# A change to a kernel

A Trainium2 kernel in raw Bass. Each change is traced through the code before it is run; then its result is given, and at the end why.

## The inputs

From the reference program:

~~~python
D_MODEL = 2048
BATCH = 1
SEQ = 256
DEPTH = 2
PLE_DIM = 256
N_MIXERS = 2
RET_HEADS = 8
RET_QK_DIM = D_MODEL // RET_HEADS
RET_V_DIM = 2 * D_MODEL // RET_HEADS
RET_PROJ = 2 * RET_HEADS * RET_QK_DIM + 2 * RET_HEADS * RET_V_DIM
RET_CHUNK = 128
ROPE_BASE = 10000.0
POOL_WIDTH = 2 * D_MODEL
POOL_WINDOWS = (2, 4, 8, 16)
POOL_GROUPS = len(POOL_WINDOWS)
POOL_GROUP_DIM = POOL_WIDTH // POOL_GROUPS
N_RET_LAYERS = (DEPTH + 1) // 2
N_POOL_LAYERS = DEPTH // 2
NORM_EPS = 1e-6
GN_EPS = 1e-5
kernel_name = "retnet_pool_interleaved_hybrid"
_drawn_inputs = setup_inputs
def setup_inputs(seed: int = 0) -> dict:
    key = jax.random.key(seed)
    ks = jax.random.split(key, 16)
    nrm = jax.random.normal
    f32 = jnp.float32
    x = nrm(ks[0], (BATCH, SEQ, D_MODEL), f32)
    p = nrm(ks[1], (DEPTH, BATCH, SEQ, PLE_DIM), f32)
    ret_norm = 1.0 + 0.02 * nrm(ks[2], (N_RET_LAYERS, D_MODEL), f32)
    ret_w_in = nrm(ks[3], (N_RET_LAYERS, D_MODEL, RET_PROJ), f32) * D_MODEL ** -0.5
    ret_w_out = nrm(ks[4], (N_RET_LAYERS, RET_HEADS * RET_V_DIM, D_MODEL), f32) * (RET_HEADS * RET_V_DIM) ** -0.5
    pool_norm = 1.0 + 0.02 * nrm(ks[5], (N_POOL_LAYERS, D_MODEL), f32)
    pool_w_in = nrm(ks[6], (N_POOL_LAYERS, D_MODEL, 2 * POOL_WIDTH), f32) * D_MODEL ** -0.5
    pool_w_group = nrm(ks[7], (N_POOL_LAYERS, POOL_GROUPS, POOL_GROUP_DIM, POOL_GROUP_DIM), f32) * POOL_GROUP_DIM ** -0.5
    pool_scale = 1.0 + 0.1 * nrm(ks[8], (N_POOL_LAYERS, POOL_WIDTH), f32)
    pool_w_out = nrm(ks[9], (N_POOL_LAYERS, POOL_WIDTH, D_MODEL), f32) * POOL_WIDTH ** -0.5
    ple_norm = 1.0 + 0.02 * nrm(ks[10], (DEPTH, D_MODEL), f32)
    ple_w_gate = nrm(ks[11], (DEPTH, D_MODEL, D_MODEL), f32) * D_MODEL ** -0.5
    ple_w_proj = nrm(ks[12], (DEPTH, PLE_DIM, D_MODEL), f32) * PLE_DIM ** -0.5
    final_norm = 1.0 + 0.02 * nrm(ks[13], (D_MODEL,), f32)
    return {"x": x, "p": p, "ret_norm": ret_norm, "ret_w_in": ret_w_in, "ret_w_out": ret_w_out,
            "pool_norm": pool_norm, "pool_w_in": pool_w_in, "pool_w_group": pool_w_group,
            "pool_scale": pool_scale, "pool_w_out": pool_w_out, "ple_norm": ple_norm,
            "ple_w_gate": ple_w_gate, "ple_w_proj": ple_w_proj, "final_norm": final_norm}
def setup_inputs(seed=0):
    import zlib
    import numpy as np
    out = dict(_drawn_inputs(seed))
    spreads = {}
    factors = {'ret_norm': 2.847, 'pool_norm': 5.36, 'ple_norm': 50.847, 'final_norm': 7.686}
    for name, (base, spread) in spreads.items():
        noise = np.random.default_rng([zlib.crc32(name.encode()), seed]).standard_normal(out[name].shape)
        drawn = base * np.exp(spread * noise) if base else spread * noise
        out[name] = __import__('jax').numpy.asarray(drawn.astype(out[name].dtype))
    for name, factor in factors.items():
        out[name] = (out[name] * factor).astype(out[name].dtype)
    return out
~~~

## The kernel

This version passes the check below. Parts that the changes do not touch are left out, as marked.

~~~python
from contextlib import ExitStack
import concourse.bass as bass
from concourse import mybir
F32 = mybir.dt.float32
F32R = mybir.dt.float32r
I32 = mybir.dt.int32
U16 = mybir.dt.uint16
ALU = mybir.AluOpType
ACT = mybir.ActivationFunctionType
AX = mybir.AxisListType
P = 128
D = 2048
TT = 2
SEQ = TT * P
COL = 512
NC = D // COL
KD = D // P
HEADS = 8
DK = D // HEADS
WINDOWS = (2, 4, 8, 16)
GROUPS = len(WINDOWS)
GDIM = 2 * D // GROUPS
KG = GDIM // P
KP = 2
NORM_EPS = 1e-6
GN_EPS = 1e-5
UNIT = 2
PIECE = 4
RING = 4
RAW = 4
KD_U = KD // UNIT
RO_U = COL // P // UNIT
PO_U = KG // UNIT
HEAD_U = 3 * KD_U + NC * RO_U
GROUP_U = 4 * KD_U + 2 * PO_U + NC * PO_U
EMB_U = NC
GATE_U = NC * KD_U
RET0 = 0
RET1 = 3 * KD_U
CLOSE_A = RET1 + (HEADS - 1) * HEAD_U
POOL0 = CLOSE_A + EMB_U + NC * RO_U + GATE_U
POOL1 = POOL0 + 4 * KD_U + 2 * PO_U
CLOSE_B = POOL1 + (GROUPS - 1) * GROUP_U
UNITS = CLOSE_B + EMB_U + NC * PO_U + GATE_U
PIECES = UNITS * UNIT // PIECE
STAGES = 5
MAGIC = 0x5F3759DF
NEWTON = 3
LAST = ((0, 0, COL, "C"), (1, 0, COL, "C"))
RS_STEPS = 3 + 3 * NEWTON
HEAD_STEPS = 3 + RS_STEPS
O_RET = (HEADS - 2) * NC
WARM = 18
PAD = WINDOWS[-1] // 2
WINDOW_STEPS = 5
U_FIRST = (KD_U + 3, 2 * KD_U + 3)
U_LATER = (2 * KD_U - 2, 3 * KD_U - 2)
LANDING = 7
TURNS = 2 * (HEADS - 1)
Z0 = EMB_U + NC * RO_U
Z1 = EMB_U + NC * PO_U
H_TURNS = (tuple((2, c, Z0 + KD_U * (c + 1) + 6, Z0 + KD_U * (c + 1) + (13 if c < 2 else 11)) for c in range(NC - 1)),
           ())
BY_PE = [(1, c) for c in range(NC)] + [(2, c) for c in range(NC - 1, NC)] + [(3, c) for c in range(0, NC)]
POOL_TURNS = TURNS + len(H_TURNS[0])
CLOSE_TURNS = POOL_TURNS + 4 * GROUPS - 2
LATE = 3
LAST_X = 6
FIRST = [(p, k) for k in range(4) for p in "AC"] + [("A", k) for k in range(4, KD_U)] + [("C", k) for k in range(4, KD_U)]
FIRST_X = {FIRST.index(("A", k)): k for k in range(1, KD_U)}
class Steps:
    def __init__(self, eng, sem):
        self.eng, self.sem, self.n, self.base = eng, sem, 0, 0
    def mark(self, ins):
        ins.then_inc(self.sem, 1)
        self.n += 1
    def wait(self):
        self.eng.wait_ge(self.sem, self.base + self.n)
def trunk(nc, stream, first0, first1, x, xT, pT, gains, pool_scale, final_gain, rope, decay, wider, counts, ident, out):
    with ExitStack() as ctx:
        def sb(name, shape, dt):
            return ctx.enter_context(nc.sbuf_tensor(name, shape, dt))
        def sem(name):
            return ctx.enter_context(nc.semaphore(name))
        idn = sb("idn", [P, P], F32)
        gain = sb("gain", [P, STAGES - 1, KD], F32)
        pscale = sb("pscale", [P, GROUPS * KG], F32)
        ssq = sb("ssq", [P, STAGES, TT, NC], F32)
        rs = sb("rs", [P, STAGES, TT], F32)
# ... lines 90 to 98 left out
        LINE = 512
# ... lines 100 to 111 left out
        def turn_buffers(name, a, b, c):
            return (nc.alloc_sbuf_tensor_at("halves" + name, [P, TT, 2, COL], U16, offset=a),
                    nc.alloc_sbuf_tensor_at("halvesT" + name, [P, 2 * COL // P, SEQ], U16, offset=b),
                    nc.alloc_sbuf_tensor_at("words" + name, [P, COL // P, SEQ], F32, offset=c))
        in_emb = turn_buffers("_e", emb0, emb0 + 4096, emb0 + 8192)
        words = in_emb[2]
        pT_hi0 = nc.sbuf_base
        pT_hi = sb("pT_hi", [P, 2, KP, SEQ], F32R)
# ... lines 120 to 124 left out
        ARENA_KB = 48
# ... lines 126 to 128 left out
        def at(name, kb, shape, dt):
            return nc.alloc_sbuf_tensor_at(name, shape, dt, offset=arena0 + kb * 1024)
# ... lines 131 to 142 left out
        first = nc.alloc_sbuf_tensor_at("first", [P, KD + UNIT * (SEQ + COL)], F32, offset=emb0 + 8192)
# ... lines 144 to 146 left out
        def x_cols(k0, k1):
            return slice(k0 * SEQ, k1 * SEQ)
# ... lines 149 to 163 left out
        half_oT = KG // 2 * SEQ * 4
        in_close = (turn_buffers("_r", oT0 + half_oT, oT0 + KG * SEQ * 4 + half_oT, arena0 + 32 * 1024),
                    [turn_buffers(f"_p{i}", halves_at, halvesT_at, sig0) for i, (halves_at, halvesT_at) in enumerate(
                        ((arena0 + 40 * 1024, arena0 + 44 * 1024), (pT_hi0, pT_lo0)))])
        acc = {n: [ctx.enter_context(nc.psum_tensor(f"acc{n}{t}", [P, COL], F32)) for t in range(TT)] for n in "ABC"}
        side = [ctx.enter_context(nc.psum_tensor(f"side{b}", [P, COL], F32)) for b in range(2)]
# ... lines 170 to 246 left out
        def _(sp):
            def x_chunk(c):
                sp.dma_start(h[:, :, c * COL:(c + 1) * COL],
                             x[:, c * COL:(c + 1) * COL].rearrange("(t p) d -> p t d", p=P)).then_inc(x_landed[c], 16)
            def piece(s):
                sp.dma_start(w_raw[:, s, :], stream[s, :, :]).then_inc(w_landed[s], 16)
            sp.dma_start(first[:, 0:KD + SEQ + COL], first0).then_inc(first_landed[0], 16)
            sp.dma_start(w_raw[:, 0, UNIT * COL:], stream[0, :, UNIT * COL:]).then_inc(w_landed[0], 16)
            def xT_part(c):
                cols = x_cols(4 * c, 4 * c + 4)
                sp.dma_start(xT_raw[:, cols], xT[:, cols]).then_inc(xT_landed[c], 16)
            rounds = stream.rearrange("(i s) p n -> i s p n", s=RAW)
            def next_round(i, s):
                sp.wait_ge(lo_ready, i * (2 * RAW) + (2 * s + 2 - 2 * RAW))
                sp.dma_start(w_raw[:, s, :], rounds[i, s, :, :]).then_inc(w_landed[s], 16)
# ... lines 262 to 271 left out
            xT_part(3)
            next_round(1, 1)
            sp.dma_start(ropec[:], rope[0]).then_inc(rope_landed, 16)
            sp.dma_start(ropes[:], rope[1]).then_inc(rope_landed, 16)
            next_round(1, 2)
            next_round(1, 3)
            def transpose_halves(bufs, landing):
                for t in range(TT):
                    sp.dma_start_transpose(bufs[1][:, :, t * P:(t + 1) * P],
                                           bufs[0][:, t, :, :].rearrange("p two n -> p (two n)")).then_inc(landing, 16)
            def pieces(u0, u1, loop, n, turns, bufs):
                for q in range(u0 // 2, u1 // 2):
                    for j, u in enumerate(turns):
                        if u == 2 * q - u0:
                            sp.wait_ge(halves_ready, n + (2 * j + 2))
                            sp.sem_inc(turn_begun, 1)
                            transpose_halves(bufs[j], halvesT_landed if bufs[j] is not in_close[-1][-1] else second_landed)
                    next_round(loop + q // RAW, q % RAW)
            pieces(2 * 2 * RAW, RET1, 0, 0, (), ())
            with sp.Fori(1, HEADS) as hd:
                pieces(RET1, RET1 + HEAD_U, (hd - 1) * (HEAD_U // (2 * RAW)), hd * 4 - 4, (12, 20), [in_emb] * 2)
            pieces(CLOSE_A, POOL0, 0, 2 * TURNS, [H_TURNS[0][c][2] + 8 for c in range(2)], [in_close[0]] * 2)
            pieces(POOL0, POOL1, 0, 2 * TURNS + 4, (H_TURNS[0][2][2] + 8 - (POOL0 - CLOSE_A), 20, 28), [in_close[0], in_emb, in_emb])
            with sp.Fori(1, GROUPS) as g:
                pieces(POOL1, POOL1 + GROUP_U, (g - 1) * (GROUP_U // (2 * RAW)), g * 8 + (2 * POOL_TURNS - 4), (10, 16, 22, 30),
                       [in_emb] * 4)
            pieces(CLOSE_B, UNITS, 0, 2 * CLOSE_TURNS, (), ())
            sp.wait_ge(out_v, 2)
            sp.wait_ge(out_a, 2)
            sp.dma_start(out[0:P, :], emb[:, 0, :]).then_inc(stored, 16)
            sp.wait_ge(out_v, 3)
            sp.wait_ge(out_a, 3)
            sp.dma_start(out[P:, 0:2 * COL], emb[:, 1, 0:2 * COL]).then_inc(stored, 16)
            sp.wait_ge(out_v, 4)
            sp.dma_start(out[P:, 3 * COL:], emb[:, 1, 3 * COL:]).then_inc(stored, 16)
            sp.wait_ge(stored, 4 * 16)
        @block.gpsimd
        def _(pool):
            pool.wait_ge(xT_landed[NC - 1], 16)
            pool.dma_start(idn[:], ident).then_inc(idn_landed, 16)
            pool.dma_start(gain[:], gains).then_inc(gain_landed, 16)
            pool.dma_start(pscale[:], pool_scale).then_inc(pscale_landed, 16)
            pool.wait_ge(rope_landed, 32)
            pool.dma_start(dec[:], decay).then_inc(dec_landed, 16)
            pool.dma_start(p_raw, pT).then_inc(p_landed, 16)
            pool.wait_ge(yT_done, 1)
            pool.dma_start(wide[:], wider).then_inc(inv_landed, 16)
            pool.dma_start(inv[:], counts).then_inc(inv_landed, 16)
# ... lines 320 to 322 left out
        def _(pe):
            def products(t, s, pair, hi, lo, k0, first, last, a=0, n=COL):
                for b in range(UNIT):
                    xh = hi[:, k0 + b, t * P:(t + 1) * P]
                    xl = lo[:, k0 + b, t * P:(t + 1) * P]
                    wh = w_hi[:, s, b * COL + a:b * COL + a + n]
                    wl = w_lo[:, s, b * COL + a:b * COL + a + n]
                    pe.matmul(acc[pair][t][:, 0:n], xh, wh, start=first and b == 0, stop=False)
                    pe.matmul(acc[pair][t][:, 0:n], xh, wl, start=False, stop=False)
                    mm = pe.matmul(acc[pair][t][:, 0:n], xl, wh, start=False, stop=last and b == UNIT - 1)
                return mm
            def unit(u, base, pair, hi, lo, k0, first, last, seg=0):
                pe.wait_ge(lo_ready, base + (u + 1))
                for t in range(TT):
                    mm = products(t, (seg + u) % RING, pair, hi, lo, k0, first, last)
                mm.then_inc(unit_used, 1)
            def transpose4(src, tiles):
                for j in range(4):
                    for t in range(TT):
                        mm = pe.transpose(side[j // 2][:, (j % 2) * SEQ + t * P:(j % 2) * SEQ + (t + 1) * P],
                                          src(t)[:, tiles + j * P:tiles + (j + 1) * P], idn[:])
                return mm
            def h_transposes(stage, c):
                pe.wait_ge(h_ready, NC * (stage - 1) + c + 1)
                i = BY_PE.index((stage, c))
                if i:
                    pe.wait_ge(xT_ready, NC * (BY_PE[i - 1][0] - 1) + BY_PE[i - 1][1] + 1)
                transpose4(lambda t: h[:, t, :], c * COL).then_inc(hT_done, 1)
            def y_transposes(hd):
                pe.wait_ge(y_gated, hd + 1)
                transpose4(lambda t: yn[:, t, :], 0).then_inc(yT_done, 1)
            def qk_transposes(hd):
                pe.wait_ge(qk_ready, hd + 1)
                transpose4(lambda t: qk[:, t, :], 0).then_inc(qkT_done, 1)
            def scores(hd):
                pe.wait_ge(qkT_ready, hd + 1)
                for keys, queries, o in ((slice(0, P), slice(0, SEQ), 0), (slice(P, SEQ), slice(P, SEQ), SEQ)):
                    for j in range(2):
                        st = side[0][:, o:o + queries.stop - queries.start]
                        kh, kl = qkT_hi[:, 2 + j, keys], qkT_lo[:, 2 + j, keys]
                        qh, ql = qkT_hi[:, j, queries], qkT_lo[:, j, queries]
                        pe.matmul(st, kh, qh, start=j == 0, stop=False)
                        pe.matmul(st, kh, ql, start=False, stop=False)
                        mm = pe.matmul(st, kl, qh, start=False, stop=j == 1)
                mm.then_inc(st_done, 1)
            def values(hd):
                pe.wait_ge(pr_ready, hd + 1)
                pe.wait_ge(v_ready, hd + 1)
                for b, cols, t, a, e in ((0, slice(0, P), 0, True, True), (1, slice(P, SEQ), 0, True, False),
                                         (1, slice(SEQ, SEQ + P), 1, False, True)):
                    pe.matmul(side[b][:], pr_hi[:, cols], v_hi[:, t, :], start=a, stop=False)
                    pe.matmul(side[b][:], pr_hi[:, cols], v_lo[:, t, :], start=False, stop=False)
                    mm = pe.matmul(side[b][:], pr_lo[:, cols], v_hi[:, t, :], start=False, stop=e)
                mm.then_inc(y_done, 1)
# ... lines 377 to 392 left out
            def first_head():
                first_units()
                for u, (pair, k) in enumerate(FIRST):
                    if u in FIRST_X:
                        pe.wait_ge(x0_ready, (k + 1) * UNIT)
# ... lines 398 to 434 left out
            def m_transposes(n, c):
                pe.wait_ge(m_ready, n + 1)
                transpose4(lambda t: gm[:, c, t, :], 0).then_inc(mT_done, 1)
            def group(g, base, first, seg):
                o = 0 if first else NC * PO_U
                n2 = g * 2
                if not first:
# ... lines 442 to 454 left out
                if not first:
                    pe.wait_ge(m_ready, n2)
                    pe.wait_ge(mT_ready, n2)
                    for c in range(NC):
# ... lines 459 to 462 left out
                        if c == 3:
                            pe.wait_ge(o_read, g * NC + (O_RET + 1))
                        for k in range(PO_U):
                            unit(2 * KD_U + c * PO_U + k, base, "BACB"[c], oT_hi, oT_lo, k * UNIT, k == 0,
                                 k == PO_U - 1, seg)
                if first:
                    pe.wait_ge(u_ready, n2 + 1)
# ... lines 470 to 480 left out
                pe.wait_ge(pg_ready, n2 + 1)
                for k in range(PO_U):
                    unit(4 * KD_U + o + k, base, "A", dT_hi, dT_lo, k * UNIT, k == 0, k == PO_U - 1, seg)
                if not first:
                    pe.wait_ge(o_read, g * NC + (O_RET + NC))
                for k in range(PO_U):
                    unit(4 * KD_U + PO_U + o + k, base, "B", dT_hi, dT_lo, k * UNIT, k == 0, k == PO_U - 1, seg)
            def close(layer, base, seg, ou):
                for c in range(EMB_U):
                    if c >= 2:
                        pe.wait_ge(e_read, layer * NC + c - 1)
# ... lines 492 to 514 left out
                z0 = layer * NC
                last = EMB_U + NC * ou + GATE_U
                if layer == 1:
                    last -= RING
                for u in range(EMB_U, last):
                    c, k = divmod(u - EMB_U, ou)
                    z, kz = divmod(u - EMB_U - NC * ou, KD_U)
                    if c < NC:
                        if k == 0 and c in (1, 2):
                            pe.wait_ge(e_read, z0 + c + 2)
                        if k == 0 and c == 3:
                            pe.wait_ge(h_ready, h0 + 1)
                        unit(u, base, "BACB"[c], oT_hi, oT_lo, k * UNIT, k == 0, k == ou - 1, seg)
                    else:
                        if kz == 0 and z < 3:
# ... lines 530 to 535 left out
                    for cc in range(NC):
                        if u == EMB_U + ou * (cc + 1) and (2 * layer + 1, cc) in BY_PE:
                            h_transposes(2 * layer + 1, cc)
                        if (2, cc) in BY_PE and cc < NC - 1 and layer == 0 and u == EMB_U + NC * ou + KD_U * (cc + 1) + 1:
                            h_transposes(2, cc)
            pe.wait_ge(zero_ready, 1)
# ... lines 542 to 544 left out
            with pe.Fori(1, HEADS) as hd:
                head(hd, hd * HEAD_U + (RET1 - HEAD_U))
            close(0, CLOSE_A, CLOSE_A % RING, RO_U)
            group(0, POOL0, True, POOL0 % RING)
            with pe.Fori(1, GROUPS) as g:
                group(g, g * GROUP_U + (POOL1 - GROUP_U), False, POOL1 % RING)
            close(1, CLOSE_B, CLOSE_B % RING, PO_U)
            for i, (t, a, n, pair) in enumerate(LAST):
                for k in range(KD_U - RING, KD_U):
                    if i == 0:
                        pe.wait_ge(lo_ready, UNITS - KD_U + k + 1)
                    mm = products(t, (UNITS - KD_U + k) % RING, pair, xb_hi, xb_lo, k * UNIT, False, k == KD_U - 1, a, n)
                mm.then_inc(tile_done, 1)
        @block.scalar
        def _(act):
            def split_hi(u, base, seg, landings):
                r = (seg + u) % (2 * RAW)
                if u % 2 == 0:
                    act.wait_ge(w_landed[r // 2], landings(u))
                if not (isinstance(base, int) and base + u < RING):
                    act.wait_ge(unit_used, base + (u + 1 - RING))
                act.copy(w_hi[:, r % RING, :], w_raw[:, r // 2, (r % 2) * 1024:(r % 2 + 1) * 1024]).then_inc(hi_ready, 1)
            def landed(base):
                return lambda u: ((base + u) // (2 * RAW) + 1) * 16
            def squares(stage, c):
                if stage * NC + c:
                    act.wait_ge(ssq_ready, stage * NC + c)
                if stage == 0:
                    act.wait_ge(x_landed[c], 16)
                for t in range(TT):
                    sq = act.activation(junk[:, t, :], h[:, t, c * COL:(c + 1) * COL],
                                        ACT.Square, accum_out=ssq[:, stage, t, c:c + 1])
                sq.then_inc(ssq_ready, 1)
            def stream_hi(stage, c):
                hi = xb_hi if stage % 2 else xa_hi
                if (stage, c) in BY_PE:
                    act.wait_ge(hT_done, BY_PE.index((stage, c)) + 1)
                for j in range(4):
                    k = 4 * c + j
                    src = side[j // 2][:, (j % 2) * SEQ:(j % 2 + 1) * SEQ]
                    if (stage, c) not in BY_PE:
                        src = (in_close[0] if stage == 2 else in_close[1][0])[2][:, j, :]
                    cp = act.activation(hi[:, k, :], src, ACT.Copy, scale=gain[:, stage, k:k + 1])
                    if j % 2:
                        cp.then_inc(hT_hi, 1)
            def x0_hi_part(k):
                act.wait_ge(xT_landed[k // 4], 16)
                if k == UNIT:
                    act.wait_ge(x0_ready, UNIT)
                act.activation(xa_hi[:, k, :], xT_raw[:, x_cols(k, k + 1)], ACT.Copy, scale=gain0[:, k:k + 1]).then_inc(x0_hi, 1)
            def first_units_hi():
                for u in range(2):
                    for b in range(UNIT):
                        if u == 0:
                            act.wait_ge(first_landed[b], 16)
                        if u == 1 and b == 0:
                            act.wait_ge(w_landed[0], 16)
                        i = u * UNIT + b
                        act.copy(w_hi[:, u, b * COL:(b + 1) * COL], w_first[b] if u == 0 else w_raw[:, 0, i * COL:(i + 1) * COL]
                                 ).then_inc((first_hi, hi_ready)[b], 1)
            def v_hi_part(hd, done):
                act.wait_ge(unit_used, done)
                for t in range(TT):
                    act.activation(v_hi[:, t, :], acc["C"][t][:], ACT.Copy, scale=rs[:, 0, t:t + 1]).then_inc(v_hi_ready, 1)
            def pr_hi_part(hd):
                act.wait_ge(pr_whole, hd + 1)
                act.copy(pr_hi[:], pr[:]).then_inc(pr_hi_ready, 1)
            def halves_of(src, bufs):
                for t in range(TT):
                    act.copy(bufs[0][:, t, :, :], src[:, t, :].bitcast(U16).rearrange("p (n two) -> p two n", two=2)
                             ).then_inc(halves_ready, 1)
            def words_of(n, bufs, dst, apart=False):
                if apart:
                    act.wait_ge(second_landed, 16 * TT)
                else:
                    act.wait_ge(halvesT_landed, n * (16 * TT) + 16 * TT)
                for i in range(2):
                    act.copy(dst[:].bitcast(U16).rearrange("p k (n two) -> p two k n", two=2)[:, i, :, :],
                             bufs[1][:, 4 * i:4 * i + 4, :]).then_inc(words_ready, 1)
            def h_halves(stage, c):
                act.wait_ge(h_ready, NC * (stage - 1) + c + 1)
                halves_of(h[:, :, c * COL:(c + 1) * COL], in_close[0] if stage == 2 else in_close[1][c % 2])
            def h_words(stage, c, turn):
                bufs = in_close[0] if stage == 2 else in_close[1][c % 2]
                if stage > 1 and c:
                    act.wait_ge(xT_ready, NC * (stage - 1) + c)
                words_of(turn - (stage == 3 and c == 2), bufs, bufs[2], stage == 3 and c == 1)
                act.wait_ge(words_ready, turn * 2 + 2)
                stream_hi(stage, c)
            def qk_halves(hd):
                act.wait_ge(qk_ready, hd + 1)
                halves_of(qk, in_emb)
            def qk_words(hd):
                act.wait_ge(yT_ready, hd)
                words_of(hd * 2 - 1, in_emb, words)
                act.wait_ge(words_ready, hd * 4)
                for b in range(2):
                    act.copy(qkT_hi[:, 2 * b:2 * b + 2, :], words[:, 2 * b:2 * b + 2, :]).then_inc(qkT_hi_ready, 1)
            def y_halves(hd):
                act.wait_ge(y_gated, hd + 1)
                halves_of(yn, in_emb)
            def y_words(hd):
                act.wait_ge(qkT_ready, hd + 1)
                words_of(hd * 2, in_emb, words)
                act.wait_ge(words_ready, hd * 4 + 2)
                for b in range(2):
                    act.copy(oT_hi[:, 2 * b:2 * b + 2, :], words[:, 2 * b:2 * b + 2, :]).then_inc(yT_hi, 1)
            def qkT_hi_part(hd):
                act.wait_ge(qkT_done, hd + 1)
                for b in range(2):
                    act.copy(qkT_hi[:, 2 * b:2 * b + 2, :], side[b][:].rearrange("p (k n) -> p k n", n=SEQ)
                             ).then_inc(qkT_hi_ready, 1)
            def g_sigmoid(hd, done):
                act.wait_ge(unit_used, done)
                for t in range(TT):
                    act.activation(sig[:, t, :], acc["B"][t][:], ACT.Sigmoid, scale=rs[:, 0, t:t + 1]).then_inc(sig_ready, 1)
            def y_hi_part(hd):
                act.wait_ge(yT_done, 1)
                for b in range(2):
                    act.copy(oT_hi[:, 2 * b:2 * b + 2, :], side[b][:].rearrange("p (k n) -> p k n", n=SEQ)
                             ).then_inc(yT_hi, 1)
            def emb_out(layer, c, base):
                act.wait_ge(unit_used, base + c + 1)
                for t in range(TT):
                    cp = act.copy(emb[:, t, c * COL:(c + 1) * COL], acc["AC"[c % 2]][t][:])
                cp.then_inc(e_read, 1)
            def z_sigmoid(layer, c, done):
                act.wait_ge(unit_used, done)
                for t in range(TT):
                    sg = act.activation(sig[:, t, :], acc["ACBC"[c]][t][:], ACT.Sigmoid,
                                        scale=rs[:, 2 * layer + 1, t:t + 1])
                sg.then_inc(z_read, 1)
            def finished(n, stage):
                act.wait_ge(h_ready, n + 1)
                squares(stage, n % NC)
            def u_part(n, pair, done):
                act.wait_ge(unit_used, done)
                for t in range(TT):
                    cp = act.activation(u[:, t, :], acc[pair][t][:], ACT.Copy, scale=rs[:, 2, t:t + 1])
                cp.then_inc(u_ready, 1)
            def u_halves(n):
                act.wait_ge(u_ready, n + 1)
                halves_of(u, in_emb)
            def uT_part(n, turn):
                if not (isinstance(n, int) and n == 0):
                    act.wait_ge(d_scaled, n)
                words_of(turn, in_emb, uT)
            def m_halves(n, c):
                act.wait_ge(m_ready, n + 1)
                halves_of(gm[:, c, :, :], in_emb)
            def m_words(n, k0, c, turn):
                if c:
                    act.wait_ge(mT_ready, n)
                words_of(turn, in_emb, words)
                act.wait_ge(words_ready, turn * 2 + 2)
                for j in range(4):
                    cp = act.activation(oT_hi[:, 4 * c + j, :], words[:, j, :], ACT.Copy, scale=pscale[:, bass.ds(k0 + j, 1)])
                    if j % 2:
                        cp.then_inc(mT_hi, 1)
            def d_hi_part(n, c):
                act.wait_ge(d_scaled, n + 1)
                for b in range(2):
                    act.copy(dT_hi[:, 4 * c + 2 * b:4 * c + 2 * b + 2, :], d_tmp[:, 2 * b:2 * b + 2, :]).then_inc(d_hi_ready, 1)
            def pg_sigmoid(n, pair, done, first):
                act.wait_ge(unit_used, done)
                if not first:
                    act.wait_ge(pg_ready, n)
                for t in range(TT):
                    act.activation(sig[:, t, :], acc[pair][t][:], ACT.Sigmoid, scale=rs[:, 2, t:t + 1]).then_inc(psig_ready, 1)
            def m_hi_part(n, k0, c):
                act.wait_ge(mT_done, n - (2 * GROUPS - 3))
                for j in range(4):
                    cp = act.activation(oT_hi[:, 4 * c + j, :], side[j // 2][:, (j % 2) * SEQ:(j % 2 + 1) * SEQ], ACT.Copy,
                                        scale=pscale[:, bass.ds(k0 + j, 1)])
                    if j % 2:
                        cp.then_inc(mT_hi, 1)
# ... lines 721 to 740 left out
                    if not first and u == KD_U + 4:
                        qk_halves(hd)
                    if not first and u == 2 * KD_U + 4:
                        qk_words(hd)
                    if first and u == 16:
                        qkT_hi_part(hd)
                    if u == (2 * KD_U + o if not first else 20):
                        pr_hi_part(hd)
                    if u == 2 * KD_U + 2:
                        if first:
                            act.wait_ge(rs_ready, 1)
                        v_hi_part(hd, base + 2 * KD_U)
            def group(g, base, first, seg, landings):
                o = 0 if first else NC * PO_U
                n2 = g * 2
                turn = POOL_TURNS if first else POOL_TURNS - 2 + g * 4
                turns = U_FIRST if first else U_LATER
                for u in range(4 * KD_U + 2 * PO_U + o):
                    split_hi(u, base, seg, landings)
                    if first and u == 2:
                        z_sigmoid(0, NC - 1, base)
                    if first and u == 5:
                        finished(2 * NC - 1, 2)
                    if first and H_TURNS[0] and u == LATE:
                        h_words(2, NC - 2, POOL_TURNS - 1)
                    if first and u == LAST_X:
                        stream_hi(2, NC - 1)
                    if not first and u == 0:
                        m_halves(n2 - 2, 0)
                    if not first and u == KD_U - 2:
                        m_words(n2 - 2, g * KG - KG, 0, turn)
                        m_halves(n2 - 1, 1)
                    if not first and u == 2 * KD_U - 3:
                        m_words(n2 - 1, g * KG - KG // 2, 1, turn + 1)
                    if u == KD_U + 2:
                        if first:
                            act.wait_ge(rs_ready, 3)
                        u_part(n2, "A", base + KD_U)
                    if u == 2 * KD_U + 2:
                        u_part(n2 + 1, "C", base + 2 * KD_U)
                    for i, at_u in enumerate(turns):
                        if u == at_u:
                            u_halves(n2 + i)
                        if u == at_u + LANDING:
                            uT_part(n2 + i, turn + (i if first else i + 2))
                        if u == at_u + LANDING + WINDOW_STEPS + 1:
                            d_hi_part(n2 + i, i)
                    if u == 3 * KD_U + o + 2:
                        pg_sigmoid(n2, "A", base + (3 * KD_U + o), first)
                    if u == 4 * KD_U + o + 2:
                        pg_sigmoid(n2 + 1, "C", base + (4 * KD_U + o), False)
            def close(layer, base, ou):
                seg = base % (2 * RAW)
                turn0 = (TURNS, CLOSE_TURNS)[layer]
                for u in range(EMB_U + NC * ou + GATE_U):
                    split_hi(u, base, seg, landed(base))
                    if u == 3 and layer == 1:
                        m_hi_part(2 * GROUPS - 2, (GROUPS - 1) * KG, 0)
                    if u == 2 and layer == 0:
                        g_sigmoid(HEADS - 1, base)
                    if u == 5:
                        if layer == 0:
                            y_hi_part(HEADS - 1)
                        else:
                            m_hi_part(2 * GROUPS - 1, (GROUPS - 1) * KG + KG // 2, 1)
                    for c in range(NC):
                        if u == c + 3:
                            emb_out(layer, c, base)
                        if u == EMB_U + NC * ou + 4 + c:
                            finished(2 * layer * NC + c, 2 * layer + 1)
                        if u == EMB_U + ou * (c + 1) + 3 and (2 * layer + 1, c) in BY_PE and not (H_TURNS[layer] and layer):
                            stream_hi(2 * layer + 1, c)
                        z = EMB_U + NC * ou + KD_U * (c + 1)
                        if u == z + 2:
                            if c == 0:
                                act.wait_ge(rs_ready, 2 * layer + 2)
                            z_sigmoid(layer, c, base + z)
                            if layer == 1:
                                finished((2 * layer + 1) * NC + c, 2 * layer + 2)
                        if u == z + 4 and layer == 0:
                            finished(NC + c, 2)
                        if u == z + 4 and layer == 0 and (2, c) in BY_PE:
                            stream_hi(2, c)
                    for i, (stage, c, at_u, join) in enumerate(H_TURNS[layer]):
                        if u == join:
                            h_words(stage, c, turn0 + i)
                        if u == at_u:
                            h_halves(stage, c)
                    if H_TURNS[1] and layer == 1 and u == Z1 + 5:
                        stream_hi(3, NC - 1)
            act.dma_start(first[:, KD + SEQ + COL:], first1).then_inc(first_landed[1], 16)
            act.dma_start(xT_raw[:, x_cols(2, 4)], xT[:, x_cols(2, 4)]).then_inc(xT_landed[0], 16)
            act.wait_ge(zero_ready, 1)
            act.activation(warm[:], junk[:, 0, 0:1], ACT.Sigmoid)
            head(0, RET0, True, landed(0))
            with act.Fori(1, HEADS) as hd:
                head(hd, hd * HEAD_U + (RET1 - HEAD_U), False,
                     lambda u: hd * (HEAD_U // 8 * 16) + ((RET1 - HEAD_U + u) // 8 + 1) * 16)
            act.wait_ge(gain_landed, 16)
            close(0, CLOSE_A, RO_U)
            act.wait_ge(pscale_landed, 16)
            group(0, POOL0, True, POOL0 % 8, landed(POOL0))
            with act.Fori(1, GROUPS) as g:
                group(g, g * GROUP_U + (POOL1 - GROUP_U), False, POOL1 % 8,
                      lambda u: g * (GROUP_U // 8 * 16) + ((POOL1 - GROUP_U + u) // 8 + 1) * 16)
            close(1, CLOSE_B, PO_U)
            def last_sigmoid(i):
                t, a, n, pair = LAST[i]
                act.wait_ge(tile_done, i + 1)
                act.activation(sig[:, t, a:a + n], acc[pair][t][:, 0:n], ACT.Sigmoid, scale=rs[:, 3, t:t + 1]
                               ).then_inc(z_tile, 1)
            def last_squares(i):
                t, a, n, _pair = LAST[i]
                act.wait_ge(h_tile, i + 1)
                act.activation(junk[:, t, a:a + n], h[:, t, D - COL + a:D - COL + a + n], ACT.Square,
                               accum_out=ssq_end[i]).then_inc(ssq_tile, 1)
            def last_out(t, c):
                act.wait_ge(rs_tile, t + 1)
                cs = slice(c * COL, (c + 1) * COL)
                act.activation(emb[:, t, cs], emb[:, t, cs], ACT.Copy, scale=rs[:, 4, t:t + 1]).then_inc(out_a, 1)
# ... lines 861 to 873 left out
        def _(dve):
            own = Steps(dve, dve_step)
            def split_lo(u, base, seg):
                r = (seg + u) % (2 * RAW)
                dve.wait_ge(hi_ready, base + (u + 1))
                dve.tensor_tensor(w_lo[:, r % RING, :], w_raw[:, r // 2, (r % 2) * 1024:(r % 2 + 1) * 1024],
                                  w_hi[:, r % RING, :].bitcast(F32), ALU.subtract).then_inc(lo_ready, 1)
# ... lines 881 to 899 left out
            def row_scale(stage):
                dve.wait_ge(ssq_ready, NC * (stage + 1))
                own.mark(dve.tensor_reduce(rstd[:], ssq[:, stage, :, :], AX.X, ALU.add))
                own.wait()
                rsqrt(rs[:, stage, :], rstd[:], 1.0 / D, NORM_EPS).then_inc(rs_ready, 1)
                dve.wait_ge(rs_ready, stage + 1)
            def stream_lo(stage, c):
                hi, lo = (xb_hi, xb_lo) if stage % 2 else (xa_hi, xa_lo)
                for j in range(4):
# ... lines 909 to 911 left out
                    src = side[j // 2][:, (j % 2) * SEQ:(j % 2 + 1) * SEQ]
                    if (stage, c) not in BY_PE:
                        src = (in_close[0] if stage == 2 else in_close[1][0])[2][:, j, :]
                    ins = dve.scalar_tensor_tensor(
                        out=lo[:, k, :], in0=src,
                        scalar=gain[:, stage, k:k + 1], in1=hi[:, k, :].bitcast(F32), op0=ALU.mult, op1=ALU.subtract)
                ins.then_inc(xT_ready, 1)
            def x0_lo_part(k):
                dve.wait_ge(x0_hi, k + 1)
                dve.scalar_tensor_tensor(out=xa_lo[:, k, :], in0=x_first[k] if k < UNIT else xT_raw[:, x_cols(k, k + 1)], scalar=gain0[:, k:k + 1],
                                         in1=xa_hi[:, k, :].bitcast(F32), op0=ALU.mult, op1=ALU.subtract
                                         ).then_inc(x0_ready, 1)
# ... lines 924 to 954 left out
            def decay_scores(hd):
                dve.wait_ge(st_done, hd + 1)
                dve.tensor_tensor(pr[:, 0:SEQ], side[0][:, 0:SEQ], dec[:, hd, :], ALU.mult)
                dve.tensor_tensor(pr[:, SEQ:SEQ + P], side[0][:, SEQ:SEQ + P], dec[:, hd, 0:P], ALU.mult).then_inc(pr_whole, 1)
            def pr_lo_part(hd):
                dve.wait_ge(pr_hi_ready, hd + 1)
                dve.tensor_tensor(pr_lo[:], pr[:], pr_hi[:].bitcast(F32), ALU.subtract).then_inc(pr_ready, 1)
            def qkT_lo_part(hd, first):
                for b in range(2):
                    dve.wait_ge(qkT_hi_ready, hd * 2 + (b + 1))
                    ins = dve.tensor_tensor(qkT_lo[:, 2 * b:2 * b + 2, :],
                                            side[b][:].rearrange("p (k n) -> p k n", n=SEQ) if first
                                            else words[:, 2 * b:2 * b + 2, :],
                                            qkT_hi[:, 2 * b:2 * b + 2, :].bitcast(F32), ALU.subtract)
                ins.then_inc(qkT_ready, 1)
            def v_lo_part(hd):
                for t in range(TT):
                    dve.wait_ge(v_hi_ready, hd * 2 + (t + 1))
                    ins = dve.scalar_tensor_tensor(out=v_lo[:, t, :], in0=acc["C"][t][:], scalar=rs[:, 0, t:t + 1],
                                                   in1=v_hi[:, t, :].bitcast(F32), op0=ALU.mult, op1=ALU.subtract)
                ins.then_inc(v_ready, 1)
# ... lines 976 to 991 left out
            def gate_y(hd):
                for t in range(TT):
                    dve.wait_ge(sig_ready, hd * 2 + (t + 1))
                    ins = dve.scalar_tensor_tensor(out=sig[:, t, :], in0=acc["B"][t][:], scalar=rs[:, 0, t:t + 1],
                                                   in1=sig[:, t, :], op0=ALU.mult, op1=ALU.mult)
                ins.then_inc(g_read, 1)
                dve.wait_ge(g_read, hd + 1)
                own.wait()
                dve.tensor_tensor(yn[:], yn[:], sig[:], ALU.mult).then_inc(y_gated, 1)
            def y_lo_part(hd, last):
                for b in range(2):
                    dve.wait_ge(yT_hi, hd * 2 + (b + 1))
                    ins = dve.tensor_tensor(oT_lo[:, 2 * b:2 * b + 2, :],
                                            side[b][:].rearrange("p (k n) -> p k n", n=SEQ) if last
                                            else words[:, 2 * b:2 * b + 2, :],
                                            oT_hi[:, 2 * b:2 * b + 2, :].bitcast(F32), ALU.subtract)
                ins.then_inc(yT_ready, 1)
            def add_gated(n):
                layer, c = n // NC, n % NC
                dve.wait_ge(z_read, n + 1)
                own.mark(dve.tensor_tensor(sig[:], sig[:], emb[:, :, c * COL:(c + 1) * COL], ALU.mult))
                own.wait()
                dve.tensor_tensor(h[:, :, c * COL:(c + 1) * COL], h[:, :, c * COL:(c + 1) * COL], sig[:], ALU.add
                                  ).then_inc(h_ready, 1)
            def window_step(g, n, i, turn):
                a, b = sums[(i + 1) % 2], sums[i % 2]
                core = slice(PAD, PAD + SEQ)
                if i == 0:
                    dve.wait_ge(words_ready, turn * 2 + 2)
                    if not (isinstance(n, int) and n == 0):
                        dve.wait_ge(d_ready, n)
# ... lines 1023 to 1037 left out
            def d_lo_part(n, c):
                for b in range(2):
                    dve.wait_ge(d_hi_ready, n * 2 + (b + 1))
                    ks = slice(4 * c + 2 * b, 4 * c + 2 * b + 2)
                    ins = dve.tensor_tensor(dT_lo[:, ks, :], d_tmp[:, 2 * b:2 * b + 2, :], dT_hi[:, ks, :].bitcast(F32),
                                            ALU.subtract)
                ins.then_inc(d_ready, 1)
            def gate_p(n, c, pair):
                for t in range(TT):
                    dve.wait_ge(psig_ready, n * 2 + (t + 1))
                    ins = dve.scalar_tensor_tensor(out=gm[:, c, t, :], in0=acc[pair][t][:], scalar=rs[:, 2, t:t + 1],
                                                   in1=sig[:, t, :], op0=ALU.mult, op1=ALU.mult)
                ins.then_inc(pg_ready, 1)
            def mix(n, c, pair, done):
                dve.wait_ge(unit_used, done)
                for t in range(TT):
                    ins = dve.tensor_tensor(gm[:, c, t, :], acc[pair][t][:], gm[:, c, t, :], ALU.mult)
                ins.then_inc(m_ready, 1)
            def m_lo_part(n, k0, c, last=False):
                for j in range(4):
                    if j % 2 == 0:
                        dve.wait_ge(mT_hi, n * 2 + (j // 2 + 1))
                    ins = dve.scalar_tensor_tensor(
                        out=oT_lo[:, 4 * c + j, :],
                        in0=side[j // 2][:, (j % 2) * SEQ:(j % 2 + 1) * SEQ] if last else words[:, j, :],
                        scalar=pscale[:, bass.ds(k0 + j, 1)], in1=oT_hi[:, 4 * c + j, :].bitcast(F32),
                        op0=ALU.mult, op1=ALU.subtract)
                ins.then_inc(mT_ready, 1)
# ... lines 1066 to 1106 left out
            def group(g, base, first, seg):
                o = 0 if first else NC * PO_U
                n2 = g * 2
                turn = POOL_TURNS if first else POOL_TURNS - 2 + g * 4
                turns = U_FIRST if first else U_LATER
                for u in range(4 * KD_U + 2 * PO_U + o):
                    split_lo(u, base, seg)
                    if first and u == 2:
                        add_gated(NC - 1)
                    if first and H_TURNS[0] and u == LATE:
                        stream_lo(2, NC - 2)
                    if first and u == LAST_X:
                        stream_lo(2, NC - 1)
                        row_scale(2)
# ... lines 1121 to 1129 left out
                    for c in range(NC):
                        if not first and u == 2 * KD_U + PO_U * (c + 1) + 2:
                            dve.wait_ge(unit_used, base + (2 * KD_U + PO_U * (c + 1)))
                            for t in range(TT):
                                hc = h[:, t, c * COL:(c + 1) * COL]
                                ins = dve.tensor_tensor(hc, acc["BACB"[c]][t][:], hc, ALU.add)
                            ins.then_inc(o_read, 1)
                    for i, at_u in enumerate(turns):
                        step = u - at_u - LANDING
                        if first and i == 0 and step == 0:
                            dve.wait_ge(inv_landed, 32)
                        if 0 <= step <= WINDOW_STEPS:
                            window_step(g, n2 + i, step, turn + (i if first else i + 2))
                        if step == WINDOW_STEPS + 1:
                            d_lo_part(n2 + i, i)
                    if u == 3 * KD_U + o + 2:
                        gate_p(n2, 0, "A")
                    if u == 4 * KD_U + o + 2:
                        gate_p(n2 + 1, 1, "C")
                    if u == 4 * KD_U + o + PO_U + 2:
                        mix(n2, 0, "A", base + (4 * KD_U + o + PO_U))
            def close(layer, base, ou):
                seg = base % (2 * RAW)
                for u in range(EMB_U + NC * ou + GATE_U):
                    split_lo(u, base, seg)
                    if u == 3 and layer == 1:
# ... lines 1156 to 1166 left out
                    for c in range(NC):
                        e = EMB_U + ou * (c + 1)
                        if u == e + 2:
                            dve.wait_ge(unit_used, base + e)
# ... lines 1171 to 1173 left out
                            ins.then_inc(h_ready, 1)
                        if u == e + 3 and (2 * layer + 1, c) in BY_PE and not (H_TURNS[layer] and layer):
                            stream_lo(2 * layer + 1, c)
                        z = EMB_U + NC * ou + KD_U * (c + 1)
                        if c == 0 and u == z + 1:
                            row_scale(2 * layer + 1)
                        if u == z + 2:
                            add_gated(layer * NC + c)
                            if layer == 1:
                                final_gain_on(c)
                        if u == z + 4 and layer == 0 and (2, c) in BY_PE:
                            stream_lo(2, c)
                    for stage, c, at_u, join in H_TURNS[layer]:
                        if u == join:
                            stream_lo(stage, c)
                    if H_TURNS[1] and layer == 1 and u == Z1 + 5:
                        stream_lo(3, NC - 1)
            def final_gain_on(c):
                if c == 0:
                    dve.wait_ge(fgain_landed, 16)
                dve.wait_ge(h_ready, 3 * NC + c + 1)
                dve.tensor_tensor(emb[:, :, c * COL:(c + 1) * COL], h[:, :, c * COL:(c + 1) * COL],
                                  fgain[:, c * COL:(c + 1) * COL].unsqueeze(1).to_broadcast([P, TT, COL]), ALU.mult
                                  ).then_inc(fin_ready, 1)
# ... lines 1198 to 1219 left out
            def last_gated(i):
                t, a, n, _pair = LAST[i]
                cs = slice(D - COL + a, D - COL + a + n)
                dve.wait_ge(z_tile, i + 1)
                own.mark(dve.tensor_tensor(sig[:, t, a:a + n], sig[:, t, a:a + n], emb[:, t, cs], ALU.mult))
                own.wait()
                dve.tensor_tensor(h[:, t, cs], h[:, t, cs], sig[:, t, a:a + n], ALU.add).then_inc(h_tile, 1)
            def rest_of_row(t):
                own.mark(dve.tensor_reduce(rstd[:, t:t + 1], ssq[:, 4, t, 0:NC - 1], AX.X, ALU.add))
                own.wait()
                own.mark(dve.tensor_scalar(nx2[:, t:t + 1], rstd[:, t:t + 1], 1.0 / D, NORM_EPS, ALU.mult, ALU.add))
                own.wait()
# ... lines 1232 to 1251 left out
            def last_out(t, c):
                cs = slice(c * COL, (c + 1) * COL)
                dve.tensor_scalar(emb[:, t, cs], emb[:, t, cs], rs[:, 4, t:t + 1], None, ALU.mult).then_inc(out_v, 1)
# ... lines 1255 to 1271 left out
def _tables():
# ... lines 1273 to 1286 left out
    return {
        "rope": rope.astype(f), "decay": decay.astype(f), "wider": np.tile(wider.reshape(1, -1), (P, 1)).astype(f),
        "counts": np.broadcast_to(inv[None], (P, GROUPS, SEQ)).astype(f), "ident": np.eye(P, dtype=f),
    }
def _stream(ret_in, ret_out, pool_in, pool_group, pool_out, gate_w, proj_w):
# ... lines 1292 to 1294 left out
    def product(w, k_tiles, k0, *cols):
        for k in range(k0, k0 + k_tiles, UNIT):
            rows = w[k * P:(k + UNIT) * P].reshape(UNIT, P, -1)
            at = 0
            for c, width in cols:
                unit = stream[n[0]]
                unit[:, :, at:at + width] = rows[:, :, c:c + width].transpose(1, 0, 2)
                at += width
            n[0] += 1
    def chunks(w, k_tiles, k0):
        for c in range(NC):
            product(w, k_tiles, k0, (c * COL, COL))
    DV = 2 * DK
# ... lines 1308 to 1332 left out
def kernel(x, p, ret_norm, ret_w_in, ret_w_out, pool_norm, pool_w_in, pool_w_group, pool_scale, pool_w_out,
# ... lines 1334 to 1359 left out
    args = {k[3:-5]: nc.dram_tensor(k, v.shape, F32, kind="ExternalInput").ap() for k, v in arrays.items()}
    out = nc.dram_tensor("out_dram", (SEQ, D), F32, kind="ExternalOutput").ap()
# ... lines 1362 to 1365 left out
~~~

## The check

Each version is built for the chip and then run in the instruction-level simulator with its race detector on. The run must end, and the outputs must be finite and agree with the reference within bounds. A version can fail by a data race, a semaphore race, a deadlock, NaN or inf, wrong values, a read of memory that it has not written, or a refusal by the build. The simulator fills memory that was never written with NaN and refuses most reads of bytes that still belong to an earlier tile.

## Change 1, to the kernel above

~~~diff
--- before.py
+++ after.py
@@ -59,13 +59,13 @@
 TURNS = 2 * (HEADS - 1)
 Z0 = EMB_U + NC * RO_U
 Z1 = EMB_U + NC * PO_U
-H_TURNS = (tuple((2, c, Z0 + KD_U * (c + 1) + 6, Z0 + KD_U * (c + 1) + (13 if c < 2 else 11)) for c in range(NC - 1)),
-           ())
-BY_PE = [(1, c) for c in range(NC)] + [(2, c) for c in range(NC - 1, NC)] + [(3, c) for c in range(0, NC)]
+H_TURNS = ((),
+           tuple((3, c, EMB_U + PO_U * (c + 1) + 3, join) for c, join in enumerate((Z1 - 3, Z1 + 1, Z1 + 4))))
+BY_PE = [(1, c) for c in range(NC)] + [(2, c) for c in range(0, NC)] + [(3, c) for c in range(NC - 1, NC)]
 POOL_TURNS = TURNS + len(H_TURNS[0])
 CLOSE_TURNS = POOL_TURNS + 4 * GROUPS - 2
 LATE = 3
-LAST_X = 6
+LAST_X = 4
 FIRST = [(p, k) for k in range(4) for p in "AC"] + [("A", k) for k in range(4, KD_U)] + [("C", k) for k in range(4, KD_U)]
 FIRST_X = {FIRST.index(("A", k)): k for k in range(1, KD_U)}
 class Steps:
@@ -290,12 +290,12 @@
             pieces(2 * 2 * RAW, RET1, 0, 0, (), ())
             with sp.Fori(1, HEADS) as hd:
                 pieces(RET1, RET1 + HEAD_U, (hd - 1) * (HEAD_U // (2 * RAW)), hd * 4 - 4, (12, 20), [in_emb] * 2)
-            pieces(CLOSE_A, POOL0, 0, 2 * TURNS, [H_TURNS[0][c][2] + 8 for c in range(2)], [in_close[0]] * 2)
-            pieces(POOL0, POOL1, 0, 2 * TURNS + 4, (H_TURNS[0][2][2] + 8 - (POOL0 - CLOSE_A), 20, 28), [in_close[0], in_emb, in_emb])
+            pieces(CLOSE_A, POOL0, 0, 2 * TURNS, (), ())
+            pieces(POOL0, POOL1, 0, 2 * TURNS + 0, (20, 28), [in_emb] * 2)
             with sp.Fori(1, GROUPS) as g:
                 pieces(POOL1, POOL1 + GROUP_U, (g - 1) * (GROUP_U // (2 * RAW)), g * 8 + (2 * POOL_TURNS - 4), (10, 16, 22, 30),
                        [in_emb] * 4)
-            pieces(CLOSE_B, UNITS, 0, 2 * CLOSE_TURNS, (), ())
+            pieces(CLOSE_B, UNITS, 0, 2 * CLOSE_TURNS, [at_u + 9 for _stage, _c, at_u, _join in H_TURNS[1]], [in_close[1][c % 2] for c in range(3)])
             sp.wait_ge(out_v, 2)
             sp.wait_ge(out_a, 2)
             sp.dma_start(out[0:P, :], emb[:, 0, :]).then_inc(stored, 16)
@@ -759,7 +759,6 @@
                     split_hi(u, base, seg, landings)
                     if first and u == 2:
                         z_sigmoid(0, NC - 1, base)
-                    if first and u == 5:
                         finished(2 * NC - 1, 2)
                     if first and H_TURNS[0] and u == LATE:
                         h_words(2, NC - 2, POOL_TURNS - 1)
@@ -806,7 +805,7 @@
                     for c in range(NC):
                         if u == c + 3:
                             emb_out(layer, c, base)
-                        if u == EMB_U + NC * ou + 4 + c:
+                        if u == ((Z0 + 4, Z0 + 5, Z0 + 6, Z0 + 7), (Z1 - 7, Z1 - 2, Z1 + 2, Z1 + 7))[layer][c]:
                             finished(2 * layer * NC + c, 2 * layer + 1)
                         if u == EMB_U + ou * (c + 1) + 3 and (2 * layer + 1, c) in BY_PE and not (H_TURNS[layer] and layer):
                             stream_hi(2 * layer + 1, c)
@@ -815,10 +814,7 @@
                             if c == 0:
                                 act.wait_ge(rs_ready, 2 * layer + 2)
                             z_sigmoid(layer, c, base + z)
-                            if layer == 1:
-                                finished((2 * layer + 1) * NC + c, 2 * layer + 2)
-                        if u == z + 4 and layer == 0:
-                            finished(NC + c, 2)
+                            finished((2 * layer + 1) * NC + c, 2 * layer + 2)
                         if u == z + 4 and layer == 0 and (2, c) in BY_PE:
                             stream_hi(2, c)
                     for i, (stage, c, at_u, join) in enumerate(H_TURNS[layer]):
~~~

### Trace

1. Hunks.
- Constants: `H_TURNS` moves from stage 2 to stage 3. With KD_U=8, RO_U=2, PO_U=4, EMB_U=4, Z0=12 and Z1=20 it becomes (3,0,11,17), (3,1,15,21), (3,2,19,24). `BY_PE` becomes (1,0..3), (2,0..3), (3,3). POOL_TURNS is 14, CLOSE_TURNS 28, LAST_X 4.
- SP: close A has no turns, POOL0 has (20,28) with n=28, and close B has turns at 20, 24, 28 on `in_close[1]` p0, p1, p0. These touch `halves_ready`, `halvesT_landed` and `second_landed`.
- ACT `group`: `finished(7, 2)` moves from u=5 to u=2.
- ACT `close`: stage 3 squares move to u=13, 18, 22, 27; layer 0 keeps 16..19.
- ACT `close`: `finished((2 * layer + 1) * NC + c, ...)` is at z+2 for both layers. Layer 0 had z+4.

2. Do the turn counts agree? Each turn gives `halves_ready` 2. Heads 1..7 give 14 turns, so 28. POOL0 waits for 30 and 32, matching two `u_halves`. Group g=1 has n = 8+28-4 = 32 and waits for 34, 36, 38, 40. Group g=3 has n=48 and ends at 56. Close B has n=56 and waits for 58, 60, 62. ACT's `turn` is 14 for the first group and 12+4g later (16, 20, 24), and 28 in close B. Every count agrees.

3. Landing semaphores. SP picks `second_landed` only for `in_close[-1][-1]`, which is p1, turn 1. ACT for (3,1) waits `second_landed` 32. For (3,0), n=28 means `halvesT_landed` 29*32; for (3,2), n=30-1=29 means 30*32. Turns 0 and 2 share one semaphore, but turn 2's halves are written at ACT u=19, after the u=17 join waited for all of turn 0. No wait can be met by the other turn. `words_ready` waits 58, 60, 62 match two increments per `words_of`.

4. Do SP and ACT block each other in close B? Before turn 0 SP issues the pieces at rel 0..18; the last waits `lo_ready` rel 12. ACT writes halves 0 at u=11 after `split_hi(11)`, and `h_ready` 9 comes from DVE u=10, which waits `unit_used` rel 8. Turn 0 is therefore reachable. ACT u=17 needs piece 16, already issued. Turn 1 follows piece 22 (`lo_ready` rel 16); ACT halves 1 are at u=15, and the join at 21 needs piece 20, issued just after turn 0. Turn 2 follows piece 26, waiting lo rel 20; ACT halves 2 are at u=19 and the join at 24 comes after lo 20 can be produced. No cycle.

5. PE side of stage 3. Unit 20 is the first gate unit and needs chunk 0, whose `stream_lo` is at DVE u=17. `h_transposes(3,3)` fires after unit 20 and waits `h_ready` 12 from DVE u=22. DVE u=22 needs `split_hi(22)`, which needs `unit_used` rel 19, and its own wait is rel 20; both are met. Chunk 1 serves units 22, 23 and joins at 21; chunk 2 serves 24, 25 and joins at 24, where `split_hi(24)` needs only 21 used units. Chunk 3 joins at 25, needing 22 used, before unit 26. The exact PE gate waits are in left-out lines of `close`; no inference is made from them.

6. PE order of stage 2. Transposes (2,0), (2,1), (2,2) follow rel units 21, 29, 37 in close A. At the first, PE waits `h_ready` 5. ACT `z_sigmoid` at u=22 needs 20 units used; PE has 22. ACT then waits in `finished(4,2)` for the same `h_ready` 5, which DVE gives after `z_read`, not after anything later on ACT. ACT u=24 waits `hT_done` 5, index 4 plus 1. The side banks: (2,0) waits `xT_ready` 4, (2,1) waits 5, (2,2) waits 6. Each wait covers DVE's last read, which itself follows ACT's `hT_hi`. PSUM bank overlap between PE writes and these readers is closed. The Trainium skill's PSUM page calls such an overlap a hardware error, so this wait carries weight.

7. First pool group. `finished(7,2)` at u=2 follows `z_sigmoid(0,3)` and waits `h_ready` 8, from DVE `add_gated(3)` at u=2. DVE is not waiting on ACT beyond `z_read`. At u=4 ACT waits `hT_done` 8, and DVE's `row_scale(2)` waits `ssq_ready` 12, already produced at u=2. Could PE transpose (2,3) too late for u=4? ACT blocked there has produced hi 0..4, so PE can reach unit 4; the call's place is in left-out lines of `group`. Chunk 3 is first needed at unit 6. The question stays open, without a printed line showing a fault.

8. Does `(3, c) in BY_PE and not (H_TURNS[layer] and layer)` stream chunk 3 twice? In layer 1 it is false, and the `Z1 + 5` branch streams it once on each engine. In layer 0 `not ()` is true, so stage 1 is kept. The 13 `stream_lo` calls therefore remain one per (stage, chunk), in increasing order.

9. Memory of the new turns. Words lie at `sig0`, 4 KiB, the size of `sig`. Before u=17 the last reader is DVE `gate_p`; ACT's `m_hi_part` waits `mT_done`, which follows `m_ready` and thus `mix`, later on DVE. Words are reused at 21 and 24 after `xT_ready` 9 and 10. `z_sigmoid` writes `sig` at u=30 after `rs_ready` 4, issued at DVE u=29 behind `stream_lo(3,2)` on a queue the skill calls strict FIFO; `unit_used` 28 is waited too.

10. p1 halves cover `pT_hi` (2*2*256*4 = 4096 B, equal to 2*2*512*2). PE reads it in rel units 0..3; ACT u=15 has waited `unit_used` 12. The transposes into `pT_lo` follow `halves_ready` 60. p0 occupies arena 40..48 KiB; at u=11 eight units are used, so the mixing transposes and the group products are over. Which other tensors live there is in left-out lines, `fgain`'s placement among them; nothing printed shows a clash.

11. Stage 3 squares: `h_ready` 9..12 come at DVE u=10, 14, 18, 22, and ACT asks at 13, 18, 22, 27. `ssq_ready` waits 12..15 stay in order, and 16 is reached before `row_scale(3)` at 29. ACT's chunk reads for squares and halves precede DVE's `add_gated` on that chunk through `z_read`.

12. Operands: the DMA transposes are issued by SP on U16, SBUF to SBUF, as the skill's HWDGE and 2-byte rules ask. The PE transposes write the same F32 side banks.

13. Weighing: the constants of all counters agree and no printed wait cycle exists. The riskiest new access is the stage 3 words laid over `sig`, closed by `act.wait_ge(xT_ready, NC * (stage - 1) + c)` and, for the sigmoid, `act.wait_ge(rs_ready, 2 * layer + 2)`. Remaining doubt is the unseen place of `h_transposes(2, 3)` and of the arena tensors. The forecast is a pass.

Verdict before the run: it passes the check (chance of passing: 82 in 100).

### Result

The version read memory that it had not written, or went out of bounds.

~~~text
RuntimeError: Attempt to read data for sbuf tensor words_p0_84 (id: 68) accessed memory that's potentially conflicting with
  - words_p1_87 (line 115, 
~~~

## Trying a fix

The message refuses a read through `words_p0_84` of bytes that conflict with `words_p1_87`; its tail is cut. `turn_buffers` makes both tensors at `sig0`, one handle for each `in_close[1]` entry. The new (3, 1) turn in `H_TURNS` makes `h_words` take `in_close[1][1]`, so `words_of` writes through `words_p1`. The following `stream_hi(3, 1)`, and `stream_lo(3, 1)` on DVE, read `in_close[1][0][2]`, which is `words_p0`. Step 9 checked the reuse of the bytes in time, not the handle. Turns (3, 0) and (3, 2) use `words_p0` on both sides, and stage 2 has one set. A repair must give writer and readers one handle. Changing the single destination in `h_words` does it, leaves both readers alone and keeps the alternating halves buffers.

~~~diff
--- before.py
+++ after.py
@@ -629,5 +629,6 @@
                 if stage > 1 and c:
                     act.wait_ge(xT_ready, NC * (stage - 1) + c)
-                words_of(turn - (stage == 3 and c == 2), bufs, bufs[2], stage == 3 and c == 1)
+                words_of(turn - (stage == 3 and c == 2), bufs, (in_close[0] if stage == 2 else in_close[1][0])[2],
+                         stage == 3 and c == 1)
                 act.wait_ge(words_ready, turn * 2 + 2)
                 stream_hi(stage, c)
~~~

All three stage 3 turns now write and read `words_p0`, while turn 1 still takes its transposed halves from `in_close[1][1]`. The address and every count stay the same, and the `xT_ready` waits of 9 and 10 already protect each rewrite of the words. No new ordering risk arises. What remains is a fault that the refusal hid, perhaps in the third turn or where unseen arena tensors such as `fgain` lie. A pass is more likely. Chance of passing: 82 in 100.

The patched version passed the check.

The run confirms that one handle for writer and readers satisfies the check; it does not show that stored values differ, and no chip ran this version. Both names start at `sig0` with one shape, so the patch quiets the check over an unchanged program. It adds no order and gives up no part of the change. Reading `in_close[1][c % 2][2]` in both `stream_hi` and `stream_lo` would be the other mend.

## Why change 1 failed

The deciding rule comes from the task's check: most reads may not take, through one tensor's name, bytes that still belong to another tensor, even at one address. Before the change, `H_TURNS[1]` was empty and every stage 2 turn wrote and read `in_close[0][2]`. The code indicates that a chip would read the right data, since `act.wait_ge(words_ready, turn * 2 + 2)` orders ACT's read after both writes.

The trace in hindsight. Step 9 went wrong. "Words lie at `sig0`, 4 KiB" treated the words as one buffer and checked only when the bytes are reused, not under which name they are written and read. Step 3 had already separated p0 from p1 for the landing semaphores without carrying that to `bufs[2]`. Setting `in_close[1][c % 2]` for c = 1 beside the readers' `in_close[1][0]` shows the mismatch.

Step 13 then called the overlay on `sig` closed by waits, which cannot settle under which name the bytes are read. The patched version leaves those waits as they were and changes the written name alone.

Step 8 also miscounts: stages 1, 2 and 3 with four chunks each give 12 `stream_lo` calls, not 13.

To carry over. When a change activates a path whose writer and reader pick their buffer in different ways, as here by `c % 2` and by a fixed index, compare the tensor names for each turn, even where both names share an offset. This checker rejects most reads under the other name although the bytes and the semaphore order are right.
